# A change to a kernel

A Trainium2 kernel in Tile. Each change is traced through the code before it is run; then its result is given, and at the end why.

## The inputs

From the reference program:

~~~python
D_MODEL = 1024
BATCH = 1
SEQ = 1024
DEPTH = 1
CTX_LEN = 256
GRID_W = 64
RET_HEADS = 4
RET_DK = 128
RET_DV = 128
RET_QK = RET_HEADS * RET_DK
RET_V = RET_HEADS * RET_DV
DIFF_HEADS = 4
DIFF_HD = 64
DIFF_DV = 2 * DIFF_HD
DIFF_QK = DIFF_HEADS * 2 * DIFF_HD
DIFF_V = DIFF_HEADS * DIFF_DV
MIX_WIDTH = RET_V + DIFF_V
IN_COLS = 2 * RET_QK + 2 * RET_V + 2 * DIFF_QK + DIFF_V
D_FF = 2816
CONV_WIDTH = 3
CHUNK = 128
Q_BLOCK = 128
ROPE_BASE = 10000.0
EPS = 1e-6
GN_EPS = 1e-5
N_MOD = 6
kernel_name = "hybrid_retention_diffattn_dit_layer"
_drawn_inputs = setup_inputs
def setup_inputs(seed: int = 0) -> dict:
    key = jax.random.key(seed)
    ks = jax.random.split(key, 20)
    f32 = jnp.float32
    D = D_MODEL
    a = 5.0 + jnp.arange(RET_HEADS, dtype=f32)
    base_logit = jnp.log(2.0 ** a - 1.0)
    return {
        "x": jax.random.normal(ks[0], (BATCH, SEQ, D), f32),
        "c": jax.random.normal(ks[1], (BATCH, D), f32),
        "ctx": jax.random.normal(ks[2], (BATCH, CTX_LEN, D), f32),
        "c_ctx": jax.random.normal(ks[3], (D,), f32),
        "w_mod": jax.random.normal(ks[4], (DEPTH, D, N_MOD * D), f32) * (0.5 * D ** -0.5),
        "b_mod": jax.random.normal(ks[5], (DEPTH, N_MOD * D), f32) * 0.02,
        "norm1_g": 1.0 + 0.02 * jax.random.normal(ks[6], (DEPTH, D), f32),
        "w_in": jax.random.normal(ks[7], (DEPTH, D, IN_COLS), f32) * D ** -0.5,
        "ret_decay_logit": base_logit[None, None, :] + 0.1 * jax.random.normal(ks[8], (DEPTH, 2, RET_HEADS), f32),
        "ret_gn_g": 1.0 + 0.02 * jax.random.normal(ks[9], (DEPTH, 2, RET_V), f32),
        "diff_lambda": 0.1 * jax.random.normal(ks[10], (DEPTH, 4, DIFF_HD), f32),
        "diff_subln_g": 1.0 + 0.02 * jax.random.normal(ks[11], (DEPTH, DIFF_V), f32),
        "w_out": jax.random.normal(ks[12], (DEPTH, MIX_WIDTH, D), f32) * MIX_WIDTH ** -0.5,
        "norm2_g": 1.0 + 0.02 * jax.random.normal(ks[13], (DEPTH, D), f32),
        "w_up": jax.random.normal(ks[14], (DEPTH, D, 2 * D_FF), f32) * D ** -0.5,
        "conv_w": jax.random.normal(ks[15], (DEPTH, CONV_WIDTH, 2 * D_FF), f32) * CONV_WIDTH ** -0.5,
        "conv_b": 0.02 * jax.random.normal(ks[16], (DEPTH, 2 * D_FF), f32),
        "w_down": jax.random.normal(ks[17], (DEPTH, D_FF, D), f32) * D_FF ** -0.5,
        "final_g": 1.0 + 0.02 * jax.random.normal(ks[18], (D,), f32),
    }
def setup_inputs(seed=0):
    import zlib
    import numpy as np
    out = dict(_drawn_inputs(seed))
    spreads = {}
    factors = {'norm1_g': 6.214,
     'ret_gn_g': 8.0,
     'diff_lambda': 5.072,
     'diff_subln_g': 8.0,
     'norm2_g': 8.0,
     'conv_b': 8.0,
     'final_g': 2.903}
    for name, (base, spread) in spreads.items():
        noise = np.random.default_rng([zlib.crc32(name.encode()), seed]).standard_normal(out[name].shape)
        drawn = base * np.exp(spread * noise) if base else spread * noise
        out[name] = __import__('jax').numpy.asarray(drawn.astype(out[name].dtype))
    for name, factor in factors.items():
        out[name] = (out[name] * factor).astype(out[name].dtype)
    return out
~~~

## The kernel

This version passes the check below. Parts that the changes do not touch are left out, as marked.

~~~python
import itertools
from contextlib import ExitStack, nullcontext
import concourse.bass as bass
import concourse.tile as tile
from concourse import mybir
from concourse._compat import with_exitstack
F32 = mybir.dt.float32
F32R = mybir.dt.float32r
BF16 = mybir.dt.bfloat16
AF = mybir.ActivationFunctionType
ALU = mybir.AluOpType
AX = mybir.AxisListType
PSUM = bass.MemoryType.PSUM
DRAM = bass.MemoryType.DRAM
P = 128
D = 1024
KD = D // P
L = 1024
NT = L // P
LC = 256
NTC = LC // P
LK = LC + L
NKT = LK // P
H = 4
DFF = 2816
NF = DFF // P
EPS = 1e-6
GN_EPS = 1e-5
LAMBDA_INIT = 0.2
RET_SCALE = 128.0 ** -0.5
DIFF_SCALE = 64.0 ** -0.5
COL_C = 0
COL_BMOD = 16
COL_N1 = 64
COL_N2 = 72
COL_SUB = 80
COL_CW = 84
COL_CB = COL_CW + 132
NCOLS = COL_CB + 44
SQP = float(P) ** 0.5
K_ID = 0
K_REL = K_ID + P
K_Q = K_REL + 2 * H * P
K_M = K_Q + 2 * H * P
K_K = K_M + 2 * P
NCONST = K_K + 2 * H
R_BMOD = 0
R_GN = 6144
R_FG = R_GN + 1024
R_DEC = R_FG + 1024
# ... lines 51 to 57 stand in the diff
OPS = dict(S="scores", M="least", E="exp", R="ratio", C="combine", T="turn", K="turned", V="values", O="out", Q="square", f="rstd", n="norm", Y="final", h="high", l="low")
TAU = dict(S0=0.6383, M0=1.1607, E0=1.3358, S1=0.0000, M1=0.2496, E1=0.5394, R=1.5264, C=1.9075, T0=2.7282, K0=2.9894, T1=2.0034, K1=2.3845, T2=2.5020, K2=2.8031, V0=3.2166, V1=3.3979, V2=3.4379, O=3.5960, Q=3.7453, f=4.1465, n=4.3243, Y=4.9985, h=5.1177, l=5.1770)
FORCE = (mybir.EngineType.PE, mybir.EngineType.DVE, mybir.EngineType.Activation, mybir.EngineType.SP)
def r32(ap):
    return ap.bitcast(F32)
@with_exitstack
def kernel_body(
    ctx: ExitStack,
    tc: tile.TileContext,
    x: bass.AP,
    ctxt: bass.AP,
    cols: bass.AP,
    rows: bass.AP,
    consts: bass.AP,
    rope: bass.AP,
    w_mod: bass.AP,
    w_mod2: bass.AP,
    w_in: bass.AP,
    w_out: bass.AP,
    w_up: bass.AP,
    w_down: bass.AP,
    out: bass.AP,
):
    nc = tc.nc
    mm = nc.tensor.matmul
    kp = ctx.enter_context(tc.tile_pool(name="kp", bufs=1))
    edge = ctx.enter_context(tc.tile_pool(name="edge", bufs=1, side="right"))
    dr = ctx.enter_context(tc.tile_pool(name="dr", bufs=1, space=DRAM))
    cl = kp.tile([P, NCOLS], F32, name="cl")
    nc.sync.dma_start(out=cl, in_=cols)
    def pad(pool, n):
        nc.vector.memset(pool.tile([P, n // 4], F32, name="pad", bufs=1), 0.0)
    pad(kp, 96)
    pad(edge, 224)
    ident = kp.tile([P, P], F32, name="ident")
    nc.sync.dma_start(out=ident, in_=consts[:, K_ID : K_ID + P])
    mhalf = kp.tile([P, 32], F32, name="mhalf")
    nc.vector.memset(mhalf, -0.5)
    ones = kp.tile([P, P], F32, name="ones")
    nc.vector.memset(ones, 1.0)
    def rsqrt(out_ap, in_ap, mul, eps, n):
        nc.vector.tensor_scalar(out=out_ap, in0=in_ap, scalar1=mul, scalar2=eps, op0=ALU.mult, op1=ALU.add)
        return nc.gpsimd.tensor_tensor(out=out_ap, in0=out_ap, in1=mhalf[:, :n], op=ALU.pow).ins
    def in_order(start, engines=FORCE, end=None):
        last = {}
        for ins in nc.cur_bb.bb.instructions[start:end]:
            if ins.engine not in engines:
                continue
            if ins.engine in last:
                tc.add_manual_dep(ins, last[ins.engine].name, mybir.DependencyInfo(mybir.DependencyClass.NoSync, mybir.DependencyReason.DATA), reason="order")
            last[ins.engine] = ins
    def passes(ps, lt, rt, first, last, more=False):
        lh, ll = lt
        rh, rl = rt
# ... lines 112 to 114 left out
    rqk_d = [dr.tile([P, NT, 4, P], F32, name=f"rqk{h}") for h in range(H)]
# ... lines 116 to 122 left out
    x1_d = [dr.tile([P, D], F32, name=f"x1d{t}") for t in range(NT)]
# ... lines 124 to 126 left out
    yr_d = [dr.tile([P, H, 2, 512], F32, name="yrd0"), dr.tile([P, H, 512], F32, name="yrd1")]
    t1_d = [dr.tile([P, 512], F32, name=f"t1d{c}") for c in range(4)]
# ... lines 129 to 134 left out
    with ExitStack() as p1:
# ... lines 136 to 138 left out
        raws = ExitStack()
        xr = raws.enter_context(tc.tile_pool(name="xr", bufs=1, side="right"))
# ... lines 141 to 169 left out
        def split_slice(raw, whi, wlo):
            nc.scalar.copy(whi, raw)
            nc.vector.tensor_tensor(out=wlo, in0=raw, in1=r32(whi), op=ALU.subtract)
        def stream_parts(b):
            sl = []
            def load():
                kk = len(sl)
                sl.append(slice_load(w_in[b][:, 2 * kk : 2 * kk + 2, :]))
                return sl[-1]
            def get(k, c0, c1):
                return tuple(t[:, k % 2, c0:c1] for t in sl[k // 2][1:])
            return get, load
        def stream_block(b):
            get, load = stream_parts(b)
            for _ in range(KD // 2):
                split_slice(*load())
            return get
# ... lines 187 to 207 left out
        def load_step(n):
            h, t = divmod(n, NT)
# ... lines 210 to 214 left out
        class Step:
            def __init__(self, n):
                self.h, self.t = divmod(n, NT)
                for m in range(n if n == 0 else n + 3, min(n + 4, H * NT)):
# ... lines 219 to 257 left out
            def gate(self):
# ... lines 259 to 262 left out
                self.pool_ins = nc.gpsimd.tensor_tensor(out=self.y, in0=self.y, in1=self.sg, op=ALU.mult).ins
            def turn(self):
# ... lines 265 to 268 left out
                if self.t >= 4:
# ... lines 270 to 272 left out
                    if c == P:
                        nc.sync.dma_start(out=yr_d[1][:, self.h, o : o + 2 * P], in_=steps["out"][:, 0, :])
# ... lines 275 to 279 left out
                nc.vector.tensor_tensor(out=lo, in0=pt, in1=r32(hi), op=ALU.subtract)
                if c == P:
                    nc.sync.dma_start(out=yr_d[0][:, self.h, :, o : o + 2 * P], in_=r32(steps["out"]))
# ... lines 283 to 294 left out
        def states_after(seq, waiting, ask):
            kv = ahead = prev = Sb = None
            for h, c in seq + [(None, None)]:
# ... lines 298 to 302 left out
                    ahead = h, c, kv[:, 0, c % 2, :], kv[:, 1, c % 2, :]
                if cur is not None:
                    hc, cc, kk, v = cur
                    pu = pst.tile([P, P], F32, name="pub", tag="tr")
                    mm(pu, kk, v, start=True, stop=True)
                    if cc == 1:
                        prev = None
                        Sb = sb.tile([P, NT, P], F32, name="Sb") if hc < H - 1 else rt.tile([P, NT, P], F32, name="Sb", bufs=1)
                        Sbs.append(Sb)
                    dst = rt.tile([P, P], F32, name="S0", tag="Sf") if cc == 1 else Sb[:, NT - 1 if cc == 0 else cc - 3, :]
                    state_step(dst, prev, pu, hc, 1)
                    prev = dst
                if c is not None:
                    yield
        def context_keys(h):
            steps["ctx"] = load_kvg(h, 0, "c", ROW_V, 2, 1)
        def outputs():
            n_steps = H * NT
            for n in range(-2, n_steps + 4):
                new = 0 <= n + 1 < n_steps
                if new:
                    steps[n + 1] = Step(n + 1)
                    steps[n + 1].score()
                if 0 <= n - 3 < n_steps:
                    steps[n - 3].turn()
                yield
                if 0 <= n < n_steps:
                    steps[n].output()
                yield
                if 0 <= n < n_steps and n % NT < NT - 1:
                    steps[n].update(steps[n + 1])
                if new and (n + 1) % NT == 0:
                    steps[n + 1].first_state()
                if 0 <= n + 2 < n_steps and (n + 2) % NT == 0:
                    context_keys((n + 2) // NT)
                if 0 <= n - 1 < n_steps:
                    steps[n - 1].gate()
                yield
        side = {"g": iter(()), "rate": 0.0, "due": 0.0}
        along = {"g": iter(()), "rate": 0.0, "due": 0.0}
        def tick():
            for one in (side, along):
                one["due"] += one["rate"]
                while one["due"] >= 1.0:
                    one["due"] -= 1.0
                    next(one["g"], None)
        def beside(g, rate, due=0.0):
            for _ in side["g"]:
                pass
            side.update(g=g, rate=rate, due=due)
        def weight_blocks():
            shared = rp.tile([P, 2, 2, 512], F32, name="g1", tag="rtab")
            g1 = shared[:, 0]
            nc.sync.dma_start(out=g1.rearrange("p n e -> p (n e)"), in_=g1_d)
# ... lines 357 to 388 stand in the diff
                for k in range(KD):
                    passes(pt, lhs(t, k), wget(k, 0, 512), k == 0, k == KD - 1)
                    tick()
                finish(t, pt)
        def store_to(dst, func=AF.Copy, scale=1.0, c0=0, center=False):
            def fin(t, pt):
                st = ev.tile([P, 4, P], F32, name="st", bufs=3)
                nc.scalar.activation(st.rearrange("p h e -> p (h e)"), pt, func, scale=scale)
                if center:
                    mu = ev.tile([P, 32], F32, name="mu")[:, 0:4]
                    nc.vector.tensor_reduce(out=mu, in_=st, axis=AX.X, op=ALU.add)
                    nc.vector.tensor_scalar(out=mu, in0=mu, scalar1=1.0 / P, scalar2=None, op0=ALU.mult)
                    nc.vector.tensor_tensor(out=st, in0=st, in1=mu.unsqueeze(2).to_broadcast([P, 4, P]), op=ALU.subtract)
                nc.sync.dma_start(out=dst(c0 + t), in_=st)
            return fin
        def context_decayed(t, pt):
            for d, row in enumerate((ROW_KF[1], ROW_KB)):
                st = ev.tile([P, 4, P], F32, name="st", bufs=3)
                nc.vector.scalar_tensor_tensor(out=st, in0=pt.rearrange("p (h e) -> p h e", e=P), scalar=RET_SCALE, in1=kd[:, :, d].unsqueeze(2).to_broadcast([P, H, P]), op0=ALU.mult, op1=ALU.mult)
                nc.sync.dma_start(out=kvg_d[0][:, :, row, t, :], in_=st)
        def decayed(xa, h, hf):
            o = er.tile([P, 4, 2, P], F32, name="xq", tag="xhl")
            for d in range(2):
                nc.gpsimd.tensor_tensor(out=o[:, :, d], in0=xa.rearrange("p (t l) -> p t l", l=P), in1=qd[:, h, d].unsqueeze(1).to_broadcast([P, 4, P]), op=ALU.mult)
            nc.sync.dma_start(out=rqk_d[h][:, 4 * hf : 4 * hf + 4, 2:4], in_=o)
        def split_store(src, dst):
            n = src.shape[-1]
            hl = er.tile([P, 2, 512], F32R, name="xhl")
            nc.scalar.copy(hl[:, 0, :n], src)
            nc.vector.tensor_tensor(out=hl[:, 1, :n], in0=src, in1=r32(hl[:, 0, :n]), op=ALU.subtract)
            newest["sp"] = nc.sync.dma_start(out=dst.rearrange("m p a l -> (m p) a l"), in_=r32(hl[:, :, :n])).ins
        def rotated(pt, dst, rtab, blk, scale, col0, h, hf):
            xa = er.tile([P, 512], F32, name="xa")
            xb = er.tile([P, 512], F32, name="xb")
            for q in range(P // blk):
                o = (q ^ 1) * blk
                nc.scalar.activation(xb[q * blk : (q + 1) * blk, :], pt[o : o + blk, :], AF.Copy, scale=scale)
            cs = rtab[:, 0, hf * 512 : (hf + 1) * 512]
            sn = rtab[:, 1, hf * 512 : (hf + 1) * 512]
            nc.vector.scalar_tensor_tensor(out=xa, in0=pt, scalar=scale, in1=cs, op0=ALU.mult, op1=ALU.mult)
            nc.vector.tensor_tensor(out=xb, in0=xb, in1=sn, op=ALU.mult)
            newest["dve"] = nc.vector.tensor_tensor(out=xa, in0=xa, in1=xb, op=ALU.add).ins
            c0 = col0 + hf * 512
            if blk == 32:
                split_store(xa, dst[h][:, :, :, c0 : c0 + 512])
            else:
                newest["sp"] = nc.sync.dma_start(out=dst[h][:, 4 * hf : 4 * hf + 4, :], in_=xa.rearrange("p (t l) -> p t l", l=P)).ins
            return xa
        def natural_copy(xa, h, hf):
            pk = pst.tile([P, 4, P], F32, name="pk", tag="tr")
            for i in range(4):
                nc.tensor.transpose(pk[:, i, :], xa[:, i * P : (i + 1) * P], ident)
            for d, row in enumerate((ROW_KF[0], ROW_KB)):
                st = ev.tile([P, 4, P], F32, name="st", bufs=3)
# ... lines 443 to 445 left out
        def transposed(wget, dst, rtab, blk, scale, col0, order, nat=False, also=None):
            todo = []
            for h, hf in order:
# ... lines 449 to 454 left out
                xa = rotated(pt, dst, rtab, blk, scale, col0, h, hf)
                if also:
                    also(xa, h, hf)
                if nat:
                    todo.append((xa, h, hf))
# ... lines 460 to 462 left out
        def after(engine):
            return tc.issue_after(newest[engine]) if engine in newest else nullcontext()
        def modulations():
# ... lines 466 to 474 left out
            for n in range(n_steps):
# ... lines 476 to 484 left out
                for _ in range(MOD_TICKS):
                    if done is not None and k > 0:
                        next(done, None)
                    yield
                if k == KD - 1:
                    done = modulated2(i)
            for _ in range(MOD_TICKS):
                yield
            yield from done
        def modulated2(i):
            acc = maccs.pop(i)
            if i in (0, 3):
                dst = g1_d if i == 0 else g2_d
                for n in range(2):
# ... lines 499 to 503 left out
                    yield
            else:
                pg = pst.tile([P, KD, 2], F32, name="pg2", tag="tr")
                for d in range(KD):
                    mm(pg[:, d, :], acc[:, d * P : (d + 1) * P], ones[:, 0:2], start=True, stop=True)
                    yield
# ... lines 510 to 516 left out
        with ExitStack() as p0:
# ... lines 518 to 558 left out
            def modulate(tiles, d, who, hi, lo):
# ... lines 560 to 569 left out
                eng.tensor_tensor(out=lo, in0=tmp[:, :n], in1=r32(hi), op=ALU.subtract)
# ... lines 571 to 574 left out
            wget, load = stream_parts(2)
# ... lines 576 to 589 left out
            def feature_low(d):
                nc.vector.tensor_tensor(out=hT[1][0][:, d, :], in0=xraw[:, d, :], in1=r32(hT[0][0][:, d, :]), op=ALU.subtract)
# ... lines 592 to 595 left out
            def second_half():
                rows = [xs[t] for t in range(4, 8)]
                for d in range(KD):
                    modulate(rows, d, 0, hT[0][1][:, d, :], hT[1][1][:, d, :])
                    yield
# ... lines 601 to 604 left out
            def context_rows():
                raws.close()
                cp = pctx.enter_context(tc.tile_pool(name="cp", bufs=1, side="right", reuse_waits="tile"))
                cT.extend(cp.tile([P, KD, LC], F32R, name=f"cT{a}") for a in range(2))
                for t, xt in enumerate(xc):
                    normalize(xt, t)
                    yield
                for d in range(KD):
                    modulate(xc, d, 1, cT[0][:, d, :], cT[1][:, d, :])
                    yield
# ... lines 615 to 619 left out
            raw, whi, wlo = load()
# ... lines 621 to 652 left out
            nc.vector.tensor_tensor(out=wlo[:, 0, :], in0=raw[:, 0, :], in1=r32(whi[:, 0, :]), op=ALU.subtract)
# ... lines 654 to 659 left out
            nc.vector.tensor_tensor(out=wlo[:, 1, :], in0=raw[:, 1, :], in1=r32(whi[:, 1, :]), op=ALU.subtract)
            in_order(start)
            slices = {1: load()}
# ... lines 663 to 667 left out
            for d in range(KD):
                sq = squared.get(d, (None,) * 3)
                if d < KD - 1:
# ... lines 671 to 673 left out
                    if d in (0, 2):
                        slices[2 + d // 2] = load()
# ... lines 676 to 684 left out
                if d < KD - 1:
# ... lines 686 to 690 left out
                    for t in {2: (4, 5), 3: (6,)}.get(d, ()):
# ... lines 692 to 699 left out
                    for t in {2: (4, 5), 3: (6, 7)}.get(d, ()):
# ... lines 701 to 710 left out
            natural(wget, lat_lhs, range(4, NT), keep_rv)
            beside(iter(()), 0.0)
            natural(wget, ctx_lhs, range(NTC), store_to(kvg_row(ROW_V), center=True))
        er = p1.enter_context(tc.tile_pool(name="er", bufs=2, reuse_waits="tile"))
# ... lines 715 to 739 left out
        with tc.tile_pool(name="rc0", bufs=1) as r0:
# ... lines 741 to 753 left out
            nc.vector.tensor_scalar(out=nlam, in0=ls[:, 1:2], scalar1=ls[:, 0:1], scalar2=LAMBDA_INIT, op0=ALU.subtract, op1=ALU.subtract)
# ... lines 755 to 799 left out
        along.update(g=weight_blocks(), rate=PREP_RATE, due=PREP_DUE)
        natural(wg, lat_lhs, range(NT), store_to(kvg_row(ROW_G), func=AF.Silu, c0=NTC))
        wg = stream_block(6)
        beside(outputs(), 1.05, -12.0)
        natural(wg, lat_lhs, range(NT), store_to(dv_row, c0=NTC))
        for _ in along["g"]:
            pass
        with tc.issue_after(steps[8].pool_ins):
# ... lines 808 to 816 left out
        def loads(name, bufs=1, **kw):
            return aload.enter_context(tc.tile_pool(name=name, bufs=bufs, side="right", reuse_waits="tile", **kw))
# ... lines 819 to 823 left out
        n_units = NT * H
        units = {}
        class Unit:
            def __init__(self, i):
                self.i = i
                self.h, self.qt = divmod(i, NT)
# ... lines 830 to 841 left out
            def exp(self, m):
                self.p[m] = al.tile([P, LK], F32, name=f"p{m}")
                self.exp_ins = nc.scalar.activation(self.p[m], self.pa[m][:, :LK], AF.Exp, scale=-1.0, bias=self.mt[:, m : m + 1], accum_out=self.s[:, m : m + 1]).ins
# ... lines 845 to 873 left out
            def rstd(self):
                nc.vector.scalar_tensor_tensor(out=self.ss, in0=self.e, scalar=EPS * P, in1=self.ss, op0=ALU.mult, op1=ALU.add)
                self.pool_ins = nc.gpsimd.tensor_tensor(out=self.ss, in0=self.ss, in1=mhalf[:, :1], op=ALU.pow)
            def norm(self):
                nc.scalar.activation(self.o, self.o, AF.Copy, scale=self.ss)
            def final(self):
                self.y = yraw("y12" if self.qt < 4 else "y22", self.h)[:, self.qt % 4 * P : (self.qt % 4 + 1) * P]
# ... lines 881 to 884 left out
            def low(self):
                if self.qt == 3:
                    opb[self.h] = op_tile("b", self.h)
                    nc.scalar.copy(opb[self.h][:, 0, :], yraw("y12", self.h))
                    later.append(dict(out=opb[self.h][:, 1, :], in0=yraw("y12", self.h), in1=r32(opb[self.h][:, 0, :]), op=ALU.subtract))
                if self.qt == 7:
                    s2, y22, y12 = (yraw(n, self.h) for n in ("s2", "y22", "y12"))
                    later.append(dict(out=s2, in0=y22, in1=yraw("s3", self.h), op=ALU.subtract))
                    later.append(dict(out=y12, in0=y12, in1=s2, op=ALU.subtract))
# ... lines 894 to 897 left out
        def load(i):
            h, qt = divmod(i, NT)
            ms = ((1, 2), (0, 1)) if i == 0 else ((0, 2),)
            behind = iter(FIRST_LOADS if i == 0 else ())
            def spaced():
                n = next(behind, None)
                return nullcontext() if n is None else tc.issue_after(steps[n].pool_ins)
            if qt == 0:
                cur["k"] = ak[h % 2].tile([P, 2, LK], F32R, name="ks")
            if qt % 4 == 0:
                cur["q"] = (aq0, aq1)[qt // 4].tile([P, 2, 2, 4 * P], F32R, name="qhl")
            if qt % 4 == 0:
                for a in range(2):
                    with spaced():
                        nc.gpsimd.dma_start(out=cur["q"][a * 64 : (a + 1) * 64], in_=dq_d[h].rearrange("m p a l -> p a m l")[:, :, :, qt * P : (qt + 4) * P])
            if qt == 0:
                for m0, m1 in ms:
                    for a in range(2):
                        with spaced():
                            nc.gpsimd.dma_start(out=cur["k"][a * 64 : (a + 1) * 64, m0:m1], in_=dk_d[h].rearrange("m p a l -> p a m l")[:, a, m0:m1])
            if qt == 0:
                cur["v"] = av.tile([P, NKT, P], F32, name="va")
                nc.gpsimd.dma_start(out=cur["v"], in_=dv_d[:, h * P : (h + 1) * P].rearrange("(c p) e -> p c e", p=P))
            return dict(cur)
        warm = al.tile([P, 64], F32, name="warm", bufs=1)
        nc.scalar.activation(warm[:, 0:1], nlam, AF.Exp)
        fore = [load(i) for i in range(3)]
        for i in range(3):
            units[i] = Unit(i)
            vars(units[i]).update(fore[i])
        def begin(i, *todo):
            for op in todo:
                units[i].run(op)
                begun.add((i, op))
        class LastQueries:
            def __init__(self, h, hf):
                self.h, self.hf = h, hf
                self.pt = ps_a.tile([P, 512], F32, name="pl", tag="mm")
                self.xa = er.tile([P, 512], F32, name="xa")
                self.xb = er.tile([P, 512], F32, name="xb")
# ... lines 938 to 942 left out
            def swapped(self):
                for q in range(4):
                    nc.scalar.activation(self.xb[q * 32 : (q + 1) * 32, :], self.pt[(q ^ 1) * 32 : ((q ^ 1) + 1) * 32, :], AF.Copy, scale=-DIFF_SCALE)
            def cosine(self):
                nc.vector.scalar_tensor_tensor(out=self.xa, in0=self.pt, scalar=-DIFF_SCALE, in1=self.cs, op0=ALU.mult, op1=ALU.mult)
            def sine(self):
                nc.vector.tensor_tensor(out=self.xb, in0=self.xb, in1=self.sn, op=ALU.mult)
                nc.vector.tensor_tensor(out=self.xa, in0=self.xa, in1=self.xb, op=ALU.add)
            def high(self):
                self.hl = er.tile([P, 2, 512], F32R, name="xhl")
                nc.scalar.copy(self.hl[:, 0, :], self.xa)
            def low(self):
                nc.vector.tensor_tensor(out=self.hl[:, 1, :], in0=self.xa, in1=r32(self.hl[:, 0, :]), op=ALU.subtract)
            def store(self):
                c0 = self.hf * 512
                nc.sync.dma_start(out=dq_d[self.h][:, :, :, c0 : c0 + 512].rearrange("m p a l -> (m p) a l"), in_=r32(self.hl))
            def copied(self):
                nc.scalar.activation(self.xa, self.pt, AF.Copy, scale=-DIFF_SCALE)
            def rotated_on_gpsimd(self):
                for q in range(4):
                    nc.sync.dma_start(out=self.xb[q * 32 : (q + 1) * 32, :], in_=self.xa[(q ^ 1) * 32 : ((q ^ 1) + 1) * 32, :])
                self.hl = er.tile([P, 2, 512], F32R, name="xhl")
                done = []
                for o, a, b, op in (
                    (self.xa, self.xa, self.cs, ALU.mult),
                    (self.xb, self.xb, self.sn, ALU.mult),
                    (self.hl[:, 0, :], self.xa, self.xb, ALU.add),
                    (self.xa, self.xa, self.xb, ALU.add),
                    (self.hl[:, 1, :], self.xa, r32(self.hl[:, 0, :]), ALU.subtract),
                ):
                    done.append(nc.gpsimd.tensor_tensor(out=o, in0=a, in1=b, op=op).ins)
                return done[3]
        begun = set()
        start = len(nc.cur_bb.bb.instructions)
        qa, qb = [LastQueries(*by_head[i]) for i in (-2, -1)]
        begin(0, "S1", "M1", "E1")
        qa.products(0, 4)
        begin(0, "S0", "M0")
        qa.products(4, KD)
        begin(0, "E0")
        qa.cosine()
        qa.swapped()
        begin(0, "R", "C")
        qb.products(0, 2)
        begin(1, "S1", "M1")
        qa.sine()
        begin(1, "E1")
        qa.high()
        qb.products(2, 4)
        begin(1, "S0", "M0")
        qa.low()
        qa.store()
        begin(1, "E0")
        qb.products(4, 6)
        begin(2, "S1", "M1")
        qb.products(6, KD)
        qb.copied()
        begin(2, "E1", "S0")
        in_order(start, FORCE[:3])
        last_sum = qb.rotated_on_gpsimd()
        qb.store()
        psl.close()
    ctx_y = ctx.enter_context(ExitStack())
    opp = ctx_y.enter_context(tc.tile_pool(name="opp", bufs=1, reuse_waits="tile"))
    wrS = ExitStack()
    wrp = wrS.enter_context(tc.tile_pool(name="wrp", bufs=7, reuse_waits="tile"))
    def op_tile(tag, k, name=None):
        return opp.tile([P, 2, 512], F32R, name=name or f"op{tag}{k}", tag=f"{tag}{k}")
    def op_tiles(tag, name):
        return [op_tile(tag, k, f"{name}{k}") for k in range(4)]
    PLACES = dict(s2=0, s3=2, y12=4, y22=6)
    raw_tiles = {}
    def yraw(n, k):
        key = n, k // 2
        if key not in raw_tiles:
            raw_tiles[key] = opp.tile([P, 2, 512], F32, name=f"{n}{k // 2}", tag=f"r{PLACES[n] + k // 2}")
        return raw_tiles[key][:, k % 2, :]
    opb, later = {}, []
    u_ops, v_ops, a_ops = {}, {}, {}
    def first_weights():
        srcs = [(u_ops, "u", c, w13_d[c][:, 0, :]) for c in range(4)] + [(v_ops, "v", c, w2_d[c][:, 0, :]) for c in range(4)]
        raws = []
        for i in range(len(srcs) + 3):
            k = i // 2
# ... lines 1027 to 1038 stand in the diff
                    part = r32(a_ops[k - 2][:, a, :])
                    later.append(dict(out=s3, in0=(part, s3)[a], in1=(s3, part)[a], op=(ALU.subtract, ALU.add)[a]))
            if i >= 3:
                ops, tag, c, _ = srcs[i - 3]
                o = ops[c] = op_tile(tag, c)
                nc.scalar.copy(o[:, 0, :], raws[i - 3])
                later.append(dict(out=o[:, 1, :], in0=raws[i - 3], in1=r32(o[:, 0, :]), op=ALU.subtract))
            yield
    def next_op():
        if later:
            nc.gpsimd.tensor_tensor(**later.pop(0))
    prep = first_weights()
    with ExitStack() as p2:
        gap = p2.enter_context(tc.tile_pool(name="gap", bufs=1, reuse_waits="tile")).tile([P, GAP], F32, name="gap")
        at = p2.enter_context(tc.tile_pool(name="at", bufs=2, reuse_waits="tile"))
        psa = p2.enter_context(tc.tile_pool(name="psa", bufs=1, space=PSUM, reuse_waits="tile"))
        start = len(nc.cur_bb.bb.instructions)
        order = sorted(TAU.items(), key=lambda it: it[1] % 1.0)
        for n in range(n_units + 8):
            if 2 < n < n_units:
                units[n] = Unit(n)
                vars(units[n]).update(fore[n])
            for op, t in order:
                u = n - int(t)
                if 0 <= u < n_units and (u, op) not in begun:
                    units[u].run(op)
                if op == "f" and 8 <= n < n_units + 4:
                    next(prep, None)
                    with tc.issue_after(units[u].pool_ins.ins):
                        for _ in range(1 + (n > 18)):
                            next_op()
            if n == 5:
                first_aT.close()
                ak.append(loads("ak1"))
            if n + 3 < n_units:
                with tc.issue_after(units[n - 5].pool_ins.ins) if n >= 5 else nullcontext():
                    fore.append(load(n + 3))
        in_order(start)
        tc.add_manual_dep(last_sum, units[0].pool_ins.ins.name, mybir.DependencyInfo(mybir.DependencyClass.NoSync, mybir.DependencyReason.DATA), reason="order")
    while later:
        next_op()
    aload.close()
    wrS.close()
    ctx_r = ctx.enter_context(ExitStack())
    wst = ctx_r.enter_context(tc.tile_pool(name="wst", bufs=2, side="right"))
    wop = ctx_r.enter_context(tc.tile_pool(name="wop", bufs=6, side="right"))
    def split_op(src):
        hi = wop.tile([P, 4, P], F32R, name="whi")
        lo = wop.tile([P, 4, P], F32R, name="wlo")
        nc.scalar.copy(hi, src)
        nc.vector.tensor_tensor(out=lo, in0=src, in1=r32(hi), op=ALU.subtract)
        return hi, lo
    def raw_load(name, src, pool=None):
        o = (pool or wst).tile([P, KD, P], F32, name=name)
# ... lines 1093 to 1105 left out
    x1 = [(x1lp if t < 4 else x1hp).tile([P, D], F32, name=f"x1_{t}") for t in range(NT)]
    raw0 = rwp.tile([P, KD, 512], F32, name="raw0")
    sm2 = rwp.tile([P, 64], F32, name="sm2")
    def x1_load(ts):
        for t in ts:
            nc.sync.dma_start(out=x1[t], in_=x[t * P : (t + 1) * P, :])
# ... lines 1112 to 1124 left out
        else:
            nc.vector.tensor_scalar(out=raw, in0=pt, scalar1=m2[:, 1, d : d + 1], scalar2=m2[:, 0, d : d + 1], op0=ALU.mult, op1=ALU.add)
    def split_to(src, tt, c):
        nc.scalar.copy(tt[c][:, 0, :], src)
        nc.vector.tensor_tensor(out=tt[c][:, 1, :], in0=src, in1=r32(tt[c][:, 0, :]), op=ALU.subtract)
    def turned0():
        for d in range(KD):
            turned(0, d, raw0[:, d, :], d % 2 == 0)
            split_to(raw0[:, d, :], (B11, B21)[d // 4], d % 4)
            yield
    NPRE = 3
    NSUM = 2
    def up_load(j):
        return raw_load("wra", w_up[j]), raw_load("wrb", w_up[j + NF], third_b if j == NSUM else None)
    def sums_in_place(a, b):
        a1, a2, b1, b2 = a[:, 0:4, :], a[:, 4:8, :], b[:, 0:4, :], b[:, 4:8, :]
        nc.gpsimd.tensor_tensor(out=b1, in0=b1, in1=b2, op=ALU.add)
        nc.gpsimd.tensor_tensor(out=a1, in0=b1, in1=a1, op=ALU.subtract)
        nc.gpsimd.tensor_tensor(out=a2, in0=a2, in1=a1, op=ALU.subtract)
    C = 512
    left, right = slice(0, C), slice(C, D)
    with ExitStack() as p3:
        psr = p3.enter_context(tc.tile_pool(name="psr", bufs=1, space=PSUM, side="right", reuse_waits="tile"))
        pso = p3.enter_context(tc.tile_pool(name="pso", bufs=1, space=PSUM, reuse_waits="tile"))
        def others(name):
            return [(psr if r < 2 else pso).tile([P, C], F32, name=f"{name}{r}", tag=f"o{r}") for r in range(4)]
        def out_product(ps, r, y, w, first):
            rs = slice(r * P, (r + 1) * P)
            for k in range(4):
                passes(ps, (y[k][:, 0, rs], y[k][:, 1, rs]), (w[k][:, 0, :], w[k][:, 1, :]), first and k == 0, k == 3, not first)
                tick()
        def to_x1(t, cols, ps):
            nc.vector.tensor_tensor(out=x1[t][:, cols], in0=ps, in1=x1[t][:, cols], op=ALU.add)
        def split_into(o, src):
            nc.scalar.copy(o[:, 0, :], src)
            nc.vector.tensor_tensor(out=o[:, 1, :], in0=src, in1=r32(o[:, 0, :]), op=ALU.subtract)
        def c_ops(n):
            o = [wst.tile([P, 2, C], F32R, name=n, tag=("wra", "wrb")[k % 2]) for k in range(4)]
            for k in range(4):
                split_into(o[k], yraw(n, k))
            return o
        def raw_sums(n, tag):
            o = [wop.tile([P, C], F32, name=n, tag=tag) for _ in range(4)]
            for k in range(4):
                nc.sync.dma_start(out=o[k], in_=dict(t1=t1_d[k], t3=w13_d[k][:, 1, :], w21=w2_d[k][:, 0, :], w22=w2_d[k][:, 1, :])[n])
            return o
        def split_all(tag, name, srcs):
            o = op_tiles(tag, name)
            for k in range(4):
                split_into(o[k], srcs[k])
            return o
        for r in range(2):
            psr.tile([P, C], F32, name="spare", tag=f"o{r}")
        w22raw, t1raw = raw_sums("w22", "whi"), raw_sums("t1", "wlo")
# ... lines 1179 to 1185 stand in the diff
            out_product(chain[r], r, a_ops, u_ops, True)
            to_x1(r, left, chain[r])
# ... lines 1188 to 1202 stand in the diff
            to_x1(r, left, other[r])
        t1o = split_all("v", "t1o", t1raw)
        s1o = split_all("a", "s1o", [yraw("s2", k) for k in range(4)])
        for r in range(4):
            out_product(chain[r], r, s2o, t2o, False)
            to_x1(r, right, chain[r])
        t3raw = raw_sums("t3", "wlo")
        s4o = split_all("b", "s4o", [yraw("y12", k) for k in range(4)])
        other = others("of")
        for r in range(4):
            out_product(other[r], r, s1o, t1o, True)
            to_x1(4 + r, right, other[r])
        s3o = c_ops("s3")
        t3o = split_all("u", "t3o", t3raw)
        for r in range(4):
            out_product(other[r], r, s4o, w22o, False)
            to_x1(r, right, other[r])
            norm2(r)
        y22o = split_all("a", "y22o", [yraw("y22", k) for k in range(4)])
        t4o = split_all("v", "t4o", w21raw)
        B11 = [op_tile("r", k, f"B11{k}") for k in range(4)]
        B21 = [op_tile("r", 4 + k, f"B21{k}") for k in range(4)]
        turn_tile = [lambda c=itertools.cycle(range(2)): psr.tile([P, 512], F32, name="pt3", tag=f"o{next(c)}")]
        beside(turned0(), 0.5, -3.0)
        for r in range(4):
            out_product(chain[r], r, s3o, t3o, False)
            to_x1(4 + r, right, chain[r])
        pre = [raw_load("wra" if j < 2 else "wrb", w_up[j]) for j in range(NPRE)]
        early = [[split_op(a[:, c : c + 4, :]) for c in (0, 4)] for a in pre]
        raws = [up_load(j) for j in range(NSUM)]
        sums_in_place(*raws[0])
        for r in (3, 0, 1, 2):
            out_product(chain[r], r, y22o, t4o, False)
            to_x1(4 + r, left, chain[r])
            scaled = norm2(4 + r)
        with tc.issue_after(scaled):
            sums_in_place(*raws[1])
        beside(iter(()), 0.0)
    x1lS.close()
    ctx_t = ctx.enter_context(ExitStack())
    cmb = ctx_t.enter_context(tc.tile_pool(name="cmb", bufs=1, reuse_waits="tile"))
    psA = ctx_r.enter_context(tc.tile_pool(name="psA", bufs=4, space=PSUM, reuse_waits="tile"))
    psB = ctx_r.enter_context(tc.tile_pool(name="psB", bufs=2, space=PSUM, reuse_waits="tile"))
    pstS = ExitStack()
    pst = pstS.enter_context(tc.tile_pool(name="pst3", bufs=2, space=PSUM, side="right", reuse_waits="tile"))
    turn_tile[0] = lambda: pst.tile([P, 512], F32, name="pt3", tag="tr")
    T1, B22, T3, T4 = (op_tiles(tag, n) for tag, n in (("b", "T1"), ("a", "B22"), ("w", "T3"), ("v", "T4")))
    T2 = []
    tmpS = ExitStack()
    tmpT = tmpS.enter_context(tc.tile_pool(name="tmpT", bufs=1, side="right"))
    def turned1():
        def less(o, a, b):
            nc.vector.tensor_tensor(out=o, in0=a, in1=b, op=ALU.subtract)
        r12 = [t[:, c, :] for t in [opp.tile([P, 2, 512], F32, name=f"r12{i}", tag=f"u{i}") for i in range(2)] for c in range(2)]
        for c in range(4):
# ... lines 1258 to 1260 left out
            yield
        for c in range(4):
# ... lines 1263 to 1268 left out
            yield
        T2.extend(op_tiles("u", "T2"))
        for c in range(4):
            split_to(raw0[:, c, :], T2, c)
            yield
    def last_blocks():
        for c in range(4):
            b11, b21 = raw0[:, c, :], raw0[:, c + 4, :]
            nc.vector.tensor_tensor(out=b21, in0=b21, in1=b11, op=ALU.subtract)
# ... lines 1278 to 1285 left out
    def combined(j):
        a, b = raws.pop(0)
        a1, a2, b1, b2 = a[:, 0:4, :], a[:, 4:8, :], b[:, 0:4, :], b[:, 4:8, :]
        if j < NSUM:
            s3 = cmb.tile([P, 4, P], F32, name="cmb", bufs=3)
            nc.gpsimd.tensor_tensor(out=s3, in0=b2, in1=a1, op=ALU.subtract)
            return dict(p3=a2, p4=b2, p5=b1, p6=a1, p7=s3)
        s1, s2, s3 = [cmb.tile([P, 4, P], F32, name="cmb", bufs=3) for _ in range(3)]
        nc.gpsimd.tensor_tensor(out=s1, in0=b1, in1=b2, op=ALU.add)
        nc.gpsimd.tensor_tensor(out=s2, in0=s1, in1=a1, op=ALU.subtract)
        nc.gpsimd.tensor_tensor(out=s3, in0=a1, in1=b1, op=ALU.subtract)
        nc.gpsimd.tensor_tensor(out=b1, in0=a2, in1=s2, op=ALU.subtract)
        return dict(p1=a1, p2=a2, p3=b1, p4=b2, p5=s1, p6=s2, p7=s3)
# ... lines 1299 to 1326 left out
    with ExitStack() as p4:
# ... lines 1328 to 1339 left out
        raws.append(up_load(NSUM))
        held = {}
        def down_operands(j, g):
# ... lines 1343 to 1346 left out
            if not odd:
                s34 = up.tile([P, 2, 512], F32, name="s34", bufs=1)
                nc.vector.tensor_tensor(out=s34[:, 0, :], in0=lo, in1=hi, op=ALU.subtract)
# ... lines 1350 to 1354 left out
            nc.vector.tensor_tensor(out=s21[:, 0, :], in0=s21[:, 1, :], in1=held["lo"], op=ALU.subtract)
            eng.dma_start(out=a_d[1][m], in_=s21)
            nc.vector.tensor_tensor(out=held["s34"][:, 1, :], in0=lo, in1=s21[:, 0, :], op=ALU.subtract)
            eng.dma_start(out=a_d[2][m], in_=held["s34"])
        class Block:
# ... lines 1360 to 1385 left out
            def sixth_out(self):
                return nc.scalar.copy(self.ua[:, 512:], self.chain).ins
# ... lines 1388 to 1404 left out
            def middle(self, other):
                self.sixth()
                copied = self.sixth_out()
                if self.j == 3:
                    with tc.issue_after(copied):
                        other.left_middle()
                    other.left_sides()
                with tc.issue_after(copied) if self.j < 6 else nullcontext():
# ... lines 1413 to 1440 left out
        raws.append(up_load(NSUM + 1))
# ... lines 1442 to 1489 left out
        for j in range(3, NF):
            if j + 1 < NF:
                raws.append(up_load(j + 1))
# ... lines 1493 to 1526 left out
    with ExitStack() as p5:
# ... lines 1528 to 1531 left out
        def a_pair(i, m, n=2, alone=False):
# ... lines 1533 to 1540 left out
            nc.vector.tensor_tensor(out=o[:, 1, : n * C], in0=raw, in1=r32(o[:, 0, : n * C]), op=ALU.subtract)
            return [tuple(o[:, a, c * C : (c + 1) * C] for a in range(2)) for c in range(n)]
        def less(o, a, b):
            nc.vector.tensor_tensor(out=o, in0=a, in1=b, op=ALU.subtract)
# ... lines 1545 to 1548 left out
        W = {}
# ... lines 1550 to 1562 left out
        acc = [fin.tile([P, D], F32, name=f"acc{t}") for t in range(NT)]
# ... lines 1564 to 1568 left out
        sm4 = fin.tile([P, NT, 2], F32, name="sm4")
# ... lines 1570 to 1581 left out
        def gated(t, c, src=None, xt=None):
            if xt is None:
                xt = x1_half(t, c)
            dst = acc[t][:, halves[c]]
            nc.vector.tensor_tensor(out=dst, in0=dst if src is None else src, in1=g2bc[:, halves[c]], op=ALU.mult)
            nc.vector.tensor_tensor(out=dst, in0=dst, in1=xt, op=ALU.add)
# ... lines 1588 to 1603 left out
        for m in range(M):
            s2, s1 = a_pair(1, m)
            t1 = split1(W[m, 0, 0])
            less(W[m, 0, 0], W[m, 1, 1], W[m, 0, 0])
            step(c1, s2, split1(W[m, 0, 0]), False, m == M - 1, True)
            step(c2, s1, t1, m == 0, m == M - 1)
# ... lines 1610 to 1612 left out
            if 2 <= m < 6:
                gated(m - 2, 0)
# ... lines 1615 to 1618 left out
        for m in range(M):
            s3, s4 = a_pair(2, m)
            less(W[m, 0, 1], W[m, 1, 1], W[m, 0, 1])
            step(c1, s3, split1(W[m, 0, 1]), False, m == M - 1, True)
# ... lines 1623 to 1625 left out
            less(lo, W[m, 1, 0], r32(hi))
            T4s.append((hi, lo))
            if 0 < m <= NT:
                gated((m + 3) % NT, 1)
# ... lines 1630 to 1667 left out
        for t in range(4):
            for i, ops in enumerate(late_ops):
                step(c1, *ops, False, i == 3, True, [t])
            gated(4 + t, 0, c1[t], x1s[t])
# ... lines 1672 to 1700 left out
def lay_out(inputs):
# ... lines 1702 to 1716 left out
    arrays = {
# ... lines 1718 to 1726 left out
        "w_out": kmajor(a["w_out"][0], 2),
# ... lines 1728 to 1742 left out
~~~

## The check

Each version is built for the chip and then run in the instruction-level simulator with its race detector on. The run must end, and the outputs must be finite and agree with the reference within bounds. A version can fail by a data race, a semaphore race, a deadlock, NaN or inf, wrong values, a read of memory that it has not written, or a refusal by the build. The simulator fills memory that was never written with NaN and refuses most reads of bytes that still belong to an earlier tile. Tile gives a tile its slot at its first write; tiles of one tag take their slots in the order in which the code first writes them, while other ready work may be reordered; a deadlock over slots is found when the kernel is built.

## Change 1, to the kernel above

~~~diff
--- before.py
+++ after.py
@@ -51,7 +51,7 @@
 R_LAM = R_DEC + 8
 TAIL = 2
 GAP = 128
-PREP_RATE, PREP_DUE = 0.4, -8.0
+PREP_RATE, PREP_DUE = 0.22, -1.0
 SPARE = (16, 4)
 MOD_TICKS = 7
 FIRST_LOADS = (22, 23, 25, 26, 28, 30)
@@ -357,32 +357,35 @@
             blocks = {}
             def load(c, i):
                 t = blocks[c, i] = shared[:, 1] if c % 2 > i else er.tile([P, 2, 512], F32, name=f"w{i}x", tag="xhl")
-                (nc.sync if c + i < 2 else nc.gpsimd).dma_start(out=t, in_=w_out[:, :, 4 * i + c, :].rearrange("n p e -> p n e"))
-            def gated(t):
-                nc.gpsimd.tensor_tensor(out=t, in0=t, in1=g1, op=ALU.mult)
+                nc.gpsimd.dma_start(out=t, in_=w_out[:, :, 4 * i + c, :].rearrange("n p e -> p n e"))
+            def gated(t, half):
+                nc.vector.tensor_tensor(out=t[:, half, :], in0=t[:, half, :], in1=g1[:, half, :], op=ALU.mult)
             def kept(dst, o):
                 nc.gpsimd.dma_start(out=dst, in_=o)
             load(0, 0)
             load(0, 1)
+            load(1, 0)
             for c in range(4):
-                wa, wb = blocks[c, 0], blocks[c, 1]
+                wa, wb = blocks[c, 0], blocks.get((c, 1))
+                for half in range(2):
+                    yield
+                    gated(wa, half)
+                    if c and half:
+                        load(c, 1)
+                        wb = blocks[c, 1]
                 yield
-                gated(wa)
-                if c == 0:
-                    load(1, 0)
-                yield
-                gated(wb)
+                t1 = er.tile([P, 512], F32, name="t1", tag=("xa", "xb")[c % 2])
+                nc.vector.tensor_tensor(out=t1, in0=wa[:, 1, :], in1=wa[:, 0, :], op=ALU.subtract)
+                kept(t1_d[c], t1)
+                for half in range(2):
+                    yield
+                    gated(wb, half)
                 kept(w2_d[c], wb)
                 yield
-                t1 = er.tile([P, 512], F32, name="t1", tag=("xa", "xb")[c % 2])
-                nc.gpsimd.tensor_tensor(out=t1, in0=wa[:, 1, :], in1=wa[:, 0, :], op=ALU.subtract)
-                kept(t1_d[c], t1)
-                yield
-                nc.gpsimd.tensor_tensor(out=wa[:, 1, :], in0=wb[:, 1, :], in1=wa[:, 1, :], op=ALU.subtract)
+                nc.vector.tensor_tensor(out=wa[:, 1, :], in0=wb[:, 1, :], in1=wa[:, 1, :], op=ALU.subtract)
                 kept(w13_d[c], wa)
-                for n, i in ((c + 1, 1), (c + 2, 0)):
-                    if n < 4:
-                        load(n, i)
+                if c < 2:
+                    load(c + 2, 0)
         def natural(wget, lhs, tiles, finish):
             for t in tiles:
                 pt = mm_tile("pn")
@@ -1027,12 +1030,12 @@
             if i < len(srcs):
                 if i % 4 == 0:
                     yraw("s3", k)
-                    nc.sync.dma_start(out=raw_tiles["s3", k // 2], in_=yr_d[1][:, k : k + 2])
+                    nc.gpsimd.dma_start(out=raw_tiles["s3", k // 2], in_=yr_d[1][:, k : k + 2])
                 if i % 2 == 0:
                     a_ops[k] = op_tile("a", k, "y11o")
                     nc.gpsimd.dma_start(out=a_ops[k], in_=yr_d[0][:, k])
                 raws.append(wrp.tile([P, 512], F32, name="woraw"))
-                nc.sync.dma_start(out=raws[i], in_=srcs[i][3])
+                nc.gpsimd.dma_start(out=raws[i], in_=srcs[i][3])
             if i >= 4 and i % 2 == 0:
                 s3 = yraw("s3", k - 2)
                 for a in range(2):
@@ -1179,7 +1182,7 @@
         x1_load(range(4))
         t2raw = [wop.tile([P, C], F32, name="t2", tag=("whi", "wlo")[k % 2]) for k in range(4)]
         for k in range(4):
-            nc.gpsimd.tensor_tensor(out=t2raw[k], in0=w22raw[k], in1=t1raw[k], op=ALU.subtract)
+            nc.vector.tensor_tensor(out=t2raw[k], in0=w22raw[k], in1=t1raw[k], op=ALU.subtract)
         chain = [psr.tile([P, C], F32, name=f"oc{r}", tag=f"c{r}") for r in (3, 0, 1, 2)]
         chain = chain[1:] + chain[:1]
         for r in range(4):
@@ -1188,15 +1191,14 @@
         with tc.issue_after(units[n_units - 1].exp_ins):
             s2o = c_ops("s2")
         t2o = split_all("u", "t2o", t2raw)
-        with tc.issue_after(units[n_units - 1].pool_ins.ins):
-            for k in range(4):
-                for a in range(2):
-                    nc.gpsimd.tensor_tensor(out=yraw("s2", k), in0=yraw("s2", k), in1=r32(a_ops[k][:, a, :]), op=ALU.add)
-        x1_load(range(4, NT))
+        for k in range(4):
+            for a in range(2):
+                nc.vector.tensor_tensor(out=yraw("s2", k), in0=yraw("s2", k), in1=r32(a_ops[k][:, a, :]), op=ALU.add)
         w22o = split_all("w", "w22o", w22raw)
         w21raw = raw_sums("w21", "whi")
+        x1_load(range(4, NT))
         for k in range(4):
-            nc.gpsimd.tensor_tensor(out=w21raw[k], in0=w21raw[k], in1=t2raw[k], op=ALU.subtract)
+            nc.vector.tensor_tensor(out=w21raw[k], in0=w21raw[k], in1=t2raw[k], op=ALU.subtract)
         other = others("os")
         for r in range(4):
             out_product(other[r], r, opb, v_ops, True)
~~~

### Trace

1. The hunks in order.
- `PREP_RATE, PREP_DUE` goes from 0.4/-8 to 0.22/-1: the pacing of generator `along`.
- - `weight_blocks`: every `load` is now on the gpsimd queue. `gated` becomes a per-half product on vector, `t1` and the `wb - wa` difference move to vector, and the order of loads changes. Buffers touched: `shared` (tag `rtab`), `er` tags `xhl`, `xa`, `xb`, and DRAM `t1_d`, `w2_d`, `w13_d`.
- `first_weights`: the `s3` and `woraw` loads move from sync to gpsimd.
- p3: the `t2raw` subtraction moves to vector.
- p3: the `s2` additions move to vector without `issue_after`, `x1_load(range(4, NT))` moves below `raw_sums("w21", "whi")`, and the `w21raw` subtraction moves to vector.

2. Pacing. `along` is updated just before the ROW_G `natural`. That gives 8 tiles x 8 k = 64 ticks, and the `dv_row` natural gives 64 more. The first `next` comes when -1 + 0.22n >= 1, so n = 10; formerly -8 + 0.4n >= 1 gave n = 23. The yields are 2+1+2+1 = 6 per c, 24 in all. 128 ticks give about 27 calls, and `for _ in along["g"]: pass` drains any rest. Nothing is dropped, so every `t1_d`, `w2_d` and `w13_d` is written before `first_weights` in code.

3. The earlier start moves one read: `nc.sync.dma_start(out=g1..., in_=g1_d)`. Is `g1_d` written in code before tick 10? Its writer is `modulated2(0)`, where `dst = g1_d if i == 0`. i = 0 comes first in `modulations`, after about 8 x MOD_TICKS = 56 yields, while blocks 1, 2 and 3 need some 170 more. The place where that generator is started lies in left-out lines. Only if block 0 ended between ticks 10 and 23 of this natural would the move matter. That would leave much of the generator to be drained at `beside(outputs(), ...)`, which is an odd layout but not excluded by the printed lines. A small residue stays.

4. `load(c, i)` placement: `shared[:, 1] if c % 2 > i`. (0,0) xhl; (0,1) xhl; (1,0) shared; (2,0) xhl; (1,1) xhl; (3,0) shared; (2,1) xhl; (3,1) xhl. The xhl order by code is 00, 01, 20, 11, 21, 31 over bufs=2.

5. First trip, c = 0. `wb = blocks.get((0,1))` exists. Gate `wa` half 0, half 1; `if c and half` is false. `t1 = wa[1] - wa[0]` goes to `xa`. Gate `wb` twice, `kept(w2_d[0], wb)`, then `wa[1] = wb[1] - wa[1]`, `kept(w13_d[0], wa)`, `load(2,0)`. Slots A (00) and B (01) both have their last accessor above that load, so 20 takes one without waiting on later code.

6. Trip c = 1. `wa = shared[:, 1]`, loaded at the start of the generator; `wb` is None until half = 1, where `load(1, 1)` fills it before `gated(wb, ...)`. Slots: 20 is live, and 11 takes the other, whose owner ended in c = 0. At the end `load(3,0)` overwrites `shared[:, 1]` after `kept(w13_d[1], wa)` in code, which is a tracked write-after-read on the same tile. Does `load(1,0)` at the start overlap `g1`? No: `g1` is `shared[:, 0]`.

7. Trips c = 2 and 3. `load(2,1)` needs the slot of 11, whose last readers are `kept(w2_d[1])` and the final subtraction of c = 1, both above. `load(3,1)` comes after 20 and 21 have ended. `if c < 2` stops at (3,0), so all eight blocks load exactly once. No slot wait points forward, and no cycle appears. `xa`/`xb` alternate with two buffers each, and earlier `t1` tiles end at their `kept`. The `LastQueries` users of `er` come after the drain.

8. Values: every block is gated over both halves before `t1`, `w2` or `w13` uses it. `wa[:, 0]` goes out gated as the first half of `w13_d`, and `t1` reads `wa[:, 1]` before the overwrite. These are the same sums as before. `g1[:, half, :]` and `t[:, half, :]` are both [P, 512]. The operands are fp32 SBUF tiles all starting at partition 0, so the hang over differing start quadrants that the Trainium skill's VectorE page describes cannot arise.

9. `first_weights`: do the gpsimd loads lose an order that mattered? `in_order` forced SP but not Pool, yet data order comes from Tile's tracking of `yr_d[1]`, `w13_d` and `w2_d`, not from the queue. Shapes: `raw_tiles["s3", k // 2]` is [P,2,512] against `yr_d[1][:, k : k + 2]` with k = 0 and 2. The dtypes are F32 both sides, legal from gpsimd.

10. `woraw` has 7 buffers for 8 loads. i = 7 runs at n = 15 and needs raw 0, whose readers are the scalar copy of i = 3 (n = 11) and its `later` subtraction. Queue at n = 8: `l` of unit 3 appends one item, popped at n = 9. The raw 0 item is appended at n = 11 and popped the same turn. It therefore precedes load 7 in code, and now both sit on Pool in that order. ACT's forced order has copy 3 long before anything that needs raw 7. The prep call stands outside `issue_after`, so no extra edge joins these DMAs.

11. `t2raw`: `wop` has bufs=6 per tag. whi = 4 (w22) + 2, wlo = 4 (t1) + 2, which fits exactly. The vector subtraction reads loaded `w22raw` and `t1raw`, and `t2o` reads the result below it. Then `w21raw` takes 4 whi after `split_all("w", "w22o", w22raw)` has read all w22 tiles; with the 2 live t2 tiles that is 6 again. Its in-place vector subtraction precedes `t4o`.

12. `s2` additions. Readers of the old value: `c_ops("s2")` stands above, and the `later` item `y12 - s2` was emitted by `while later: next_op()`, so both come before in code. The write must wait for both, and Tile tracks that across ACT, DVE and Pool. `a_ops` are read before `s1o` takes tags `a{k}`. The dropped `issue_after` only steered Pool's order; the data dependency on the last `later` operation remains. Adding hi then lo in place is two tracked steps.

13. `x1_load(4..7)` moved. First users are `to_x1(4 + r, right, other[r])` in the `of` group, well below. The `os` group touches x1[0..3] only. On SP the w21 loads may wait for whi slots freed by the w22o splits, which do not read x1[4..7]. No cycle forms.

14. Weighing. Slot order, values, operand legality and moved engines all close on printed lines. The riskiest new access is the early `g1_d` read at tick 10, supported by block 0 being first in `modulations` but with its start left out. After it comes the in-place `s2` write, closed by the position of `c_ops("s2")` and `while later`. The forecast is a pass.

Verdict before the run: it passes the check (chance of passing: 88 in 100).

### Result

The version passed the check.

## Why change 1 passed

A near version read memory that it had not written, or went out of bounds:

~~~text
RuntimeError: Attempt to read data for sbuf tensor x1_4_7057 (id: 1059) accessed memory that's potentially conflicting with
  - p1_6805 (line 846, id: 1023)
~~~

From that version to this one:

~~~diff
--- before.py
+++ after.py
@@ -1197,4 +1197,5 @@
         w22o = split_all("w", "w22o", w22raw)
         w21raw = raw_sums("w21", "whi")
+        x1_load(range(4, NT))
         for k in range(4):
             nc.vector.tensor_tensor(out=w21raw[k], in0=w21raw[k], in1=t2raw[k], op=ALU.subtract)
~~~

The place that could most easily have broken is the set of tiles `x1[4]` to `x1[7]`. In the diff, `x1_load(range(4, NT))` is removed from above the `w22o` split and put back after `w21raw = raw_sums("w21", "whi")`. That call is the only printed one that fills these four tiles; the other, `x1_load(range(4))`, covers only the first four.

Their first printed use is `to_x1(4 + r, right, other[r])` after the `of` group, which adds `ps` to `in1=x1[t][:, cols]`. It reads the tile as well as writing it. With the call present, the DMA from `x` is each tile's first write, gives it its slot, and stands above that read.

The near version differs by this one line and lacks the call. Its message names `x1_4` as the tensor read and `p1` as the conflicting one. `p1` is a probability tile from `self.p[m] = al.tile(...)`, in the attention pool that was closed before. So the addition found bytes still belonging to that earlier tile. Moving the call below the `w21` loads is harmless, because it still stands above `to_x1(4 + r, right, other[r])`, the first use of these four tiles.

On a chip. No chip run of this version is shown, and a pass in the simulator leaves that open.

The trace in hindsight. The forecast was right. Step 13 decided it: it placed the moved `x1_load` above `to_x1(4 + r, right, other[r])`. It checked only order, and did not say that this call is the sole filler; step 14 ranked the `g1_d` read and the `s2` write as riskier.

Step 10 holds. Prep starts at n = 8, so i = 3 falls at n = 11. The item of unit 3 has left the queue by then, so the raw 0 item is popped the same turn. The two `s3` items per even i join only from i = 4, at n = 12.

Step 3 rested on left-out lines; this run met no fault there.

To carry over. When a load is moved in a diff, confirm that it is put back, that it still covers every index, and that it stands above the first operation that reads the tile, including an in-place addition.
